# A change to a kernel

A Trainium2 kernel in raw Bass. Each change is traced through the code before it is run; then its result is given, and at the end why.

## The inputs

From the reference program:

~~~python
D_MODEL = 1024
BATCH = 1
SEQ = 256
DEPTH = 2
GRID_W = 64
CTX_LEN = 256
N_MIXERS = 2
N_A_LAYERS = (DEPTH + 1) // 2
N_B_LAYERS = DEPTH // 2
D_FF = 2816
N_MOD = 9
EPS = 1e-6
ROPE_BASE = 10000.0
Q_BLOCK = 128
NEG_INF = -1e30
A_HEADS = 8
A_HEAD_DIM = 64
A_V_DIM = 2 * A_HEAD_DIM
A_QKV_COLS = 3 * A_HEADS * A_V_DIM
A_WIDTH = A_HEADS * A_V_DIM
B_Q_HEADS = 16
B_KV_HEADS = 4
B_HEAD_DIM = 64
B_GROUP = B_Q_HEADS // B_KV_HEADS
B_QKV_COLS = (B_Q_HEADS + 2 * B_KV_HEADS) * B_HEAD_DIM
B_WIDTH = B_Q_HEADS * B_HEAD_DIM
WINDOW = 128
BAND_BLOCK = 128
HEAD_DIM = 64
NORM_EPS = 1e-6
RWKV_HEADS = 8
RWKV_WIDTH = RWKV_HEADS * HEAD_DIM
RWKV_DECAY_RANK = 64
RWKV_ICLR_RANK = 64
RWKV_GATE_RANK = 128
RWKV_GN_EPS = 64e-5
NSA_Q_HEADS = 8
NSA_KV_GROUPS = 2
NSA_CMP_LEN = 32
NSA_CMP_STRIDE = 16
NSA_CMP_HIDDEN = 256
NSA_SEL_BLOCK = 64
NSA_SEL_TOPN = 16
NSA_WINDOW = 512
NSA_FORCE_SCORE = 1e9
SWA_Q_HEADS = 8
SWA_KV_HEADS = 2
SWA_WINDOW = 128
REL_BUCKETS = 32
PEER_HEADS = 8
def setup_inputs(seed=0):
    out = dict(first_inputs(seed))
    for name, value in second_inputs(seed + 1).items():
        if name != "x":
            out[name + "_2"] = value
    return out
def setup_inputs(seed=0):
    import zlib
    import numpy as np
    out = dict(_drawn_inputs(seed))
    spreads = {}
    factors = {'b_q_gain': 6.371,
     'b_k_gain': 6.087,
     'b_sink': 8.0,
     'ln2_w_2': 3.203,
     'lnf_w_2': 2.844,
     'rwkv_k_k_2': 4.841,
     'rwkv_ln_w_2': 4.67,
     'rwkv_ln_b_2': 4.17,
     'nsa_pe_k_2': 7.796,
     'swa_sinks_2': 7.122}
    for name, (base, spread) in spreads.items():
        noise = np.random.default_rng([zlib.crc32(name.encode()), seed]).standard_normal(out[name].shape)
        drawn = base * np.exp(spread * noise) if base else spread * noise
        out[name] = __import__('jax').numpy.asarray(drawn.astype(out[name].dtype))
    for name, factor in factors.items():
        out[name] = (out[name] * factor).astype(out[name].dtype)
    return out
~~~

## The kernel

This version passes the check below. Parts that the changes do not touch are left out, as marked.

~~~python
import math
from contextlib import ExitStack
import numpy as np
import concourse.bass as bass
from concourse import mybir
P = 128
F32 = mybir.dt.float32
F32R = mybir.dt.float32r
U32 = mybir.dt.uint32
I32 = mybir.dt.int32
ALU = mybir.AluOpType
ACT = mybir.ActivationFunctionType
AX = mybir.AxisListType.X
D = 1024
DC = D // P
LAT, CTX = 256, 256
TOK = LAT + CTX
# ... lines 18 to 57 left out
    def add(name, layer, row, col, width=1):
# ... lines 59 to 96 left out
    for half in range(2):
# ... lines 98 to 187 left out
def constants():
# ... lines 189 to 198 left out
    rot = np.zeros((P, P))
    for m in range(P):
        if m % 32 < 16:
            rot[m + 16, m] = -1
        else:
            rot[m - 16, m] = 1
    put("rot", rot)
# ... lines 206 to 212 left out
    put("sin", np.sin(ang))
# ... lines 214 to 235 left out
    for n, last in enumerate((256, 128)):
        oh[t5_bucket(dist), n, np.arange(OH)] = 1
        oh[32, n] = np.where((dist >= 0) & (dist < last), 0, NEG)
# ... lines 239 to 241 left out
    def __init__(self, sem, unit=1):
        self.sem, self.unit, self.seen = sem, unit, {}
# ... lines 244 to 246 left out
class Ring:
    def __init__(self, full, free, bufs):
        self.full, self.free, self.bufs = full, free, bufs
        self.claimed, self.taken = 0, 0
    def given_back(self, n=1):
        return max(self.claimed + n - len(self.bufs), 0)
    def filled(self, n=1):
        return self.taken + n
    def coming(self):
        return self.bufs[self.claimed % len(self.bufs)]
    def claim(self):
        self.claimed += 1
        return self.bufs[(self.claimed - 1) % len(self.bufs)]
    def take(self):
        self.taken += 1
        return self.bufs[(self.taken - 1) % len(self.bufs)]
def model_kernel(nc, wstream, adastream, adafirst, cond, cond_cols, vecs, consts, onehots, tokens, peer_uv, out):
    ctx = ExitStack()
    with ctx:
        def sem(name):
            return ctx.enter_context(nc.semaphore(name))
# ... lines 268 to 271 left out
        def ring(name, bufs):
            return Ring(sem(name + "_full"), sem(name + "_free"), bufs)
# ... lines 274 to 303 left out
        ps = ctx.enter_context(nc.psum_tensor("ps", [P, 8, 512], F32))
        def const(name, i=0, w=None):
            at, width = CONST_AT[name]
            w = w or width
            return cst[:, at + i * w:at + (i + 1) * w]
# ... lines 309 to 311 left out
        ident, ones, bones = const("ident"), const("ones"), const("bones")
        eps = const("eps")
        class Carve:
            def __init__(self, at=0):
                self.at = at
            def __call__(self, *shape):
# ... lines 318 to 320 left out
                assert self.at <= ARENA, self.at
# ... lines 322 to 353 left out
        act_chain, dve_chain, pool_chain = sem("act_chain"), sem("dve_chain"), sem("pool_chain")
        D_ = ring("psd", [ps[:, i, :] for i in range(4)])
        A_ = ring("psa", [ps[:, 4 + i, :] for i in range(4)])
# ... lines 357 to 373 left out
        class Weights:
            def __init__(self, pe):
                self.pe, self.at, self.owed, self.tile, self.used = pe, 0, 0, None, 0
            def next(self, *key, width=1):
                while PLAN[self.at] in (None, "+"):
                    self.at += 1
                assert PLAN[self.at] == (*key, width), (PLAN[self.at], key, width)
                tile, b = divmod(self.at, W_TILE)
                if self.tile != tile:
                    self.wait_for(*key, width=width)
                    if self.tile is not None and self.tile not in ASIDE:
# ... lines 385 to 407 left out
            def close(self):
                if self.tile is not None:
# ... lines 410 to 412 left out
        def make_mm(pe, W):
            def mm(o, lhsT, rhs, start=True, stop=True, inc=None, **kw):
                ins = pe.matmul(o, lhsT, rhs, start=start, stop=stop, **kw)
                if inc is not None:
                    ins.then_inc(inc, 1)
                elif W.used and not start:
                    ins.then_inc(aside_used, 1)
                    W.used -= 1
                elif W.owed and not start:
                    ins.then_inc(w_free, 1)
                    W.owed -= 1
                return ins
            return mm
        def pe_project(pe, W, mm, name, l, cols, T, ring_of, src, parts_ready=False):
# ... lines 427 to 447 left out
        def dve_part(dve, step, k, T, square=square_of, summed=SUMMED):
# ... lines 449 to 461 left out
        def pe_parts(pe, mm, T, idle=0, square=square_of, summed=SUMMED):
# ... lines 463 to 470 left out
            if idle:
                pe.wait_ge(D_.free, D_.given_back())
                keep_on(pe, D_.coming(), idle)
# ... lines 474 to 505 left out
        def dve_residual(dve, step, m, l, which, T, last, nxt=None, square=square_of, summed=SUMMED):
# ... lines 507 to 513 left out
            if last:
# ... lines 515 to 539 left out
        def groups_of(name, layer, cols, col=0):
            first = PLAN.index((name, layer, 0, col, 1))
            assert first % W_TILE == 0
# ... lines 543 to 545 left out
        class SplitHi:
# ... lines 547 to 550 left out
            def ahead(self):
                if self.left:
# ... lines 553 to 557 left out
                    self.act.activation(hi, raw_group(g), ACT.Copy).then_inc(w_hi_ready.sem, 1)
        split_done = [0]
        class SplitLo:
# ... lines 561 to 564 left out
            def ahead(self):
                if self.left:
                    g = self.left.pop(0)
                    self.dve.wait_ge(w_hi_ready.sem, w_hi_ready.due(self.dve))
                    hi, lo = split_ring.bufs[split_done[0] % SPLITS]
# ... lines 570 to 577 left out
        class SplitWeights:
            def __init__(self, pe, W):
                self.pe, self.W, self.group, self.owed = pe, W, None, 0
            def next(self, *key, width=1):
# ... lines 582 to 584 left out
                assert PLAN[W.at] == (*key, width), (PLAN[W.at], key)
                group, b = divmod(W.at, GROUP)
                if self.group != group:
                    self.pe.wait_ge(split_ring.full, split_ring.filled())
                    self.bufs = split_ring.take()
                    if self.group is not None:
# ... lines 591 to 593 left out
                return [w[:, b * P:(b + width) * P] for w in self.bufs]
            def mm(self, o, pairs, start, stop, inc):
                for i, (a, b) in enumerate(pairs):
                    ins = self.pe.matmul(o, a, b, start=start and i == 0, stop=stop and i == len(pairs) - 1)
                if inc is not None:
                    ins.then_inc(inc, 1)
                elif self.owed and not start:
                    ins.then_inc(split_ring.free, 1)
                    self.owed -= 1
# ... lines 603 to 612 left out
        def pe_by_chunk(pe, SW, columns, T, key, before=lambda k: None, amid=lambda k: None, behind=lambda k: None, early=lambda: None):
# ... lines 614 to 687 left out
        def pe_strip_sum(pe, mm):
            pe.wait_ge(strip_copied.sem, strip_copied.due(pe))
            for half in range(2):
                mm(strip_bank[:, 2 * P + 2 * half:2 * P + 2 * half + 2], strip_parts[:, half * P:(half + 1) * P],
                   const("strips"), inc=strip_added.sem if half else None)
        def act_strip(act, step):
            act.wait_ge(strip_full.sem, strip_full.due(act))
            step(act.activation(strip_parts, strip_bank[:, 0:2 * P], ACT.Copy))
# ... lines 696 to 702 left out
        def pe_first_norm(pe, mm, T):
            def warm(n):
                for _ in range(n):
                    pe.matmul(D_.coming()[:, 0:P], ones, ones, start=True, stop=True)
# ... lines 707 to 744 left out
        def act_first_norm(act, step, groups, T):
# ... lines 746 to 748 left out
            def tokens(k):
# ... lines 750 to 752 left out
                act.activation(h_hi[:, k, 0:T], hT[:, k, 0:T], ACT.Copy).then_inc(h_hi_ready.sem, 1)
# ... lines 754 to 778 left out
        def dve_split_norm(dve, step, groups, l, sub, T, abreast=False):
# ... lines 780 to 804 left out
        def pe_ffn(pe, W, mm, which, l, T, idle=0, first=False):
# ... lines 806 to 846 left out
        def act_ffn(act, step, which, l, sub, T, following, first=False):
# ... lines 848 to 859 left out
            def hidden(j):
                act.wait_ge(raw_ready.sem, raw_ready.due(act))
                act.activation(hid_hi[:, j, 0:T], hid_raw[:, 0:T], ACT.Copy).then_inc(high_ready.sem, 1)
# ... lines 863 to 881 left out
        def dve_ffn(dve, step, which, l, sub, T, following, ada=(), nxt=None, first=False):
# ... lines 883 to 912 left out
        M = Carve(SPLIT_END)
        qT, kT = M(8, TOK), M(8, TOK)
        vA = M(4, D)
# ... lines 916 to 919 left out
        qn_ring = ring("qn", [hT[:, 6, i * LAT:(i + 1) * LAT] for i in range(2)])
        a_gain = small[:, 9:10]
        tmp_a, tmp_b = hT[:, 7, 0:LAT], hT[:, 7, LAT:TOK]
# ... lines 923 to 930 left out
        def pe_rot(pe, mm):
            pe.wait_ge(qn_ring.full, qn_ring.filled())
            qn = qn_ring.take()
            pe.wait_ge(D_.free, D_.given_back())
            mm(D_.claim()[:, 0:LAT], const("rot"), qn).then_inc(D_.full, 1)
        def act_squared(act, step, T):
# ... lines 937 to 941 left out
            act.activation(raw[:, 0:T], bank[:, 0:T], ACT.Copy).then_inc(raw_ring.full, 1)
# ... lines 943 to 954 left out
        def dve_normed(dve, step, out_, gain, T):
            dve.wait_ge(raw_ring.full, raw_ring.filled())
            dve.wait_ge(rs_ring.full, rs_ring.filled())
            dve.wait_ge(qn_ring.free, qn_ring.given_back())
            raw, r, qn = raw_ring.take(), rs_ring.take(), qn_ring.claim()
# ... lines 960 to 966 left out
            step(dve.tensor_tensor(out_[:, 0:LAT], qn, const("cos"), ALU.mult))
            dve.sem_inc(qn_ring.full, 1)
        def dve_turned(dve, step, out_):
            dve.wait_ge(D_.full, D_.filled())
            bank = D_.take()
            o = out_[:, 0:LAT]
            step(dve.tensor_tensor(tmp_a[:, 0:LAT], bank[:, 0:LAT], const("sin"), ALU.mult))
            dve.sem_inc(qn_ring.free, 1)
            dve.sem_inc(D_.free, 1)
            step(dve.tensor_tensor(o, o, tmp_a[:, 0:LAT], ALU.add))
# ... lines 977 to 985 left out
        def act_square_high(act):
            act.activation(sq_hi[:, :], sqh_ring.bufs[act_highs[0] % 2], ACT.Copy).then_inc(high_ready.sem, 1)
            act_highs[0] += 1
        def dve_square_low(dve, step):
            dve.wait_ge(high_ready.sem, high_ready.due(dve))
            sq = sqh_ring.bufs[dve_lows[0] % 2]
# ... lines 992 to 996 left out
        A_OUTS = [(qT[:, i], a_gain) for i in range(8)] + [(kT[:, i], v("a_k_gain")) for i in range(8)]
        def pe_a_qkv(pe, W, mm):
            SW = SplitWeights(pe, W)
            def values(half, ks, banks):
                for k in ks:
                    w = SW.next("a_w_qkv", 0, k * P, 2 * D + half * 512, width=4)
                    for t in range(4):
                        SW.mm(banks[t], three(h_parts(k, t * P, (t + 1) * P), w), k == 0, k == DC - 1,
                              D_.full if k == DC - 1 else None)
# ... lines 1006 to 1019 left out
            for i in range(2, A_COLS - 1):
                column(i, {1: lambda: pe_sum_parts(pe, first_sum)} if i == 2 else {})
                pe_sum_in_parts(pe)
                if i < A_COLS - 2:
                    pe_rot(pe, mm)
            values(0, range(DC), four_banks())
            column(A_COLS - 1, {2: lambda: pe_rot(pe, mm), 4: lambda: pe_rot(pe, mm)})
            pe_sum_in_parts(pe)
# ... lines 1028 to 1036 stand in the diff
            act.wait_ge(cst_loaded, 16)
            step(act.activation(bones_r[:, :], bones, ACT.Copy))
            for i in range(A_COLS):
                act_squared(act, step, TOK)
                if i:
                    act_root(act, step, TOK)
                act_square_high(act)
                for _ in range(1 if i < A_COLS - 2 else 5 if i == A_COLS - 2 else 0):
                    weights.ahead()
# ... lines 1046 to 1060 stand in the diff
            for i in range(last - 1):
                weights.ahead()
                dve_normed(dve, step, *A_OUTS[i], TOK)
                dve_square_low(dve, step)
                if 0 < i < last - 2:
                    dve_turned(dve, step, A_OUTS[i - 1][0])
            for _ in range(4):
                weights.ahead()
            values(0)
            weights.ahead()
            for i in (last - 3, last - 2):
                dve_turned(dve, step, A_OUTS[i][0])
            dve_normed(dve, step, *A_OUTS[last - 1], TOK)
# ... lines 1074 to 1083 stand in the diff
            step(dve.tensor_reduce(small[:, 2:4], prod.rearrange("p (a d) -> p a d", a=2), AX, ALU.add))
# ... lines 1085 to 1091 stand in the diff
            act.sem_inc(lam_exp.sem, 1)
        A_UNITS = [(h, q) for q in range(4) for h in range(A_HEADS)]
        LAG = 3
        U = Carve()
        a_probs = [U(2, TOK) for _ in range(3)]
        a_mixed = [U(TOK) for _ in range(3)]
        turned = [U(4, P) for _ in range(4)]
        nmax = U(8, 2)
        rsum = U(8, 2)
        assert U.at <= SPLIT_END
        a_banks = [ps[:, 0:2], ps[:, 2:4]]
        turn_banks = [ps[:, 4], ps[:, 5]]
        value_banks = [ps[:, 6], ps[:, 7]]
        class Attention:
            def __init__(self, name):
                self.scored, self.peaked, self.raised, self.even, self.turned, self.kept, self.valued, self.stored = (
                    sem(f"{name}_{k}") for k in
                    ("scored", "peaked", "raised", "even", "turned", "kept", "valued", "stored"))
        SA, SB, SN = Attention("a"), Attention("b"), Attention("n")
        def keys_of(q):
# ... lines 1112 to 1117 stand in the diff
                    k0, k1 = keys_of(q)
                    if i >= 2:
                        pe.wait_ge(SA.raised, i - 1)
                    s = a_banks[i % 2]
                    for c in range(2):
                        r = slice(c * HD, (c + 1) * HD)
                        mm(s[:, c, 0:k1 - k0], qT[r, h, q * P:(q + 1) * P], kT[r, h, k0:k1],
                           inc=SA.scored if c else None)
# ... lines 1126 to 1133 left out
                if i > LAG:
# ... lines 1135 to 1142 left out
                    for j in range(nk):
                        mm(o[:, 0:P], vA[:, k0 // P + j, h * P:(h + 1) * P], t[:, j, :], j == 0, j == nk - 1,
# ... lines 1145 to 1148 left out
        def pe_head_sum(pe, mm, h):
            if h < A_HEADS:
# ... lines 1151 to 1153 left out
                assert h >= 2 or bank is A_.bufs[h]
# ... lines 1155 to 1160 left out
        def act_a_attend(act, step):
            n = len(A_UNITS)
            for i in range(n + LAG):
                if i >= LAG:
# ... lines 1165 to 1168 left out
                    act.activation(turned[u % 4][:, 0:w // P, :],
                                   turn_banks[u % 2][:, 0:w].rearrange("p (a b) -> p a b", b=P),
                                   ACT.Copy).then_inc(SA.kept, 1)
# ... lines 1172 to 1221 left out
        def act_a_out(act, step):
            weights = SplitHi(act, with_next(groups_of("a_w_o", 0, D), ffn_groups("post", 0)), ahead=1)
            for h in range(A_HEADS + 1):
# ... lines 1225 to 1234 left out
                if h >= 1:
                    act.wait_ge(raw_ready.sem, raw_ready.due(act))
                    act.activation(h_hi[:, h - 1, :], oT[:, h - 1, :], ACT.Copy).then_inc(h_hi_ready.sem, 1)
# ... lines 1238 to 1279 left out
        assert N.at <= SPLIT_END
        B_PAIRS = [(u, q) for u in range(B_HEADS // 2) for q in range(QT)]
        KV_COLS = 256 // P
        B_OUTS = [(kB[:, i], v("b_k_gain"), TOK) for i in range(KV_COLS)] + [(qB[:, i], b_gain, LAT) for i in range(8)]
        DOUBLED_AT = (4, 5)
        def pe_b_qkv(pe, W, mm):
            SW = SplitWeights(pe, W)
            n = len(B_OUTS)
            def values(ks):
                for k in ks:
                    w = SW.next("b_w_qkv", 0, k * P, D + 256, width=2)
                    for t in range(4):
                        SW.mm(banks[t][:, 0:256], three(h_parts(k, t * P, (t + 1) * P), w), k == 0, k == DC - 1,
                              D_.full if k == DC - 1 else None)
            pe_split_project(pe, SW, "b_w_qkv", B_COLS[:2], TOK, A_, 2)
            pe_sum(pe, mm, TOK)
            for i in range(2, n):
                pe_split_project(pe, SW, "b_w_qkv", [B_COLS[i]], B_OUTS[i][2], A_)
                if i == n - 1:
                    pe_rot(pe, mm)
                    pe_sum(pe, mm, LAT)
                else:
                    pe_sum(pe, mm, B_OUTS[i - 1][2])
                    pe_rot(pe, mm)
                if i in DOUBLED_AT:
                    m = DOUBLED_AT.index(i)
                    pe.wait_ge(kb_ready.sem, kb_ready.due(pe))
                    for g in range(2):
                        pe.wait_ge(D_.free, D_.given_back())
                        mm(D_.claim(), const("sel", g, P)[g * HD:(g + 1) * HD, :], kB[g * HD:(g + 1) * HD, m, :]
                           ).then_inc(D_.full, 1)
            pe.wait_ge(D_.free, D_.given_back(4))
            banks = [D_.claim() for _ in range(4)]
            values(range(2))
            pe_sum(pe, mm, LAT)
            values(range(2, DC))
            pe_rot(pe, mm)
            pe_rot(pe, mm)
            SW.close()
        kb_ready = signal("kb_ready")
        def dve_b_qkv(dve, step):
            step(dve.tensor_scalar(b_gain, v("b_q_gain"), SCALE, None, ALU.mult))
            weights = dve_split_norm(dve, step, B_QKV, 1, 1, TOK)
            last = len(B_OUTS) - 1
            for i in range(last - 1):
                weights.ahead()
                if i >= 2:
                    dve_turned(dve, step, B_OUTS[i - 2][0])
# ... lines 1328 to 1336 left out
            assert not weights.left
            for i in (last - 3, last - 2):
                dve_turned(dve, step, B_OUTS[i][0])
            for i in (last - 1, last):
# ... lines 1341 to 1345 left out
            for i in (last - 1, last):
                dve_turned(dve, step, B_OUTS[i][0])
        def act_b_qkv(act, step):
# ... lines 1349 to 1355 left out
            assert not weights.left
# ... lines 1357 to 1389 left out
        def act_b_attend(act):
            n = len(B_PAIRS)
            for i in range(n + LAG):
                if i >= LAG:
                    u = i - LAG
                    act.wait_ge(SB.turned, u + 1)
                    act.activation(b_turned[u % 3], ps[:, 4:6].rearrange("p x (a b) -> p x a b", b=P),
                                   ACT.Copy).then_inc(SB.kept, 1)
# ... lines 1398 to 1404 left out
        def dve_b_attend(dve, step):
            step(dve.tensor_scalar(sink_neg, v("b_sink", 0, B_HEADS), -1.0, None, ALU.mult))
            n = len(B_PAIRS)
            for i in range(n + LAG + 2):
                if i < n:
# ... lines 1410 to 1414 left out
                    step(dve.tensor_tensor(s, s, const("window", q, TOK)[:, far].unsqueeze(1).to_broadcast([P, 2, P]),
# ... lines 1416 to 1514 left out
        def pe_rwkv_in(pe, W, mm, l):
# ... lines 1516 to 1543 left out
            pe.wait_ge(A_.free, A_.claimed)
            nsa_bank[l, 0] = A_.bufs[(A_.claimed + 3) % 4]
            nsa_columns[l] = NsaColumns(pe, W, mm, l)
            nsa_columns[l].early(DC)
        def act_rwkv_in(act, step, l):
# ... lines 1549 to 1557 left out
            for m in range(RC):
                act.wait_ge(A_.full, A_.filled())
                bank = A_.take()
                act.activation(gate[:, m], bank[:, 0:LAT], ACT.Copy).then_inc(A_.free, 1)
# ... lines 1562 to 1568 left out
            for m in range(RC):
                act.wait_ge(A_.full, A_.filled())
                bank = A_.take()
                step(act.activation(lcum[:, m], bank[:, 0:LAT], ACT.Copy))
# ... lines 1573 to 1577 left out
        def dve_rwkv_in(dve, step, l):
# ... lines 1579 to 1603 left out
            for m in range(RC):
                step(dve.tensor_tensor_scan(lcum[:, m], const("carry"), ld[:, m], 0.0, ALU.mult, ALU.add))
# ... lines 1606 to 1639 left out
            def step(self, bank):
                n, k = divmod(self.done, DC)
                self.done += 1
                self.mm(bank[:, 0:LAT], self.W.next("w_in", self.l, k * P, NSA_COLS[n]), hT[:, k, 0:LAT],
                        k == 0, k == DC - 1, N_.full if k == DC - 1 else None)
# ... lines 1645 to 1658 left out
        def three_of(ring_of, done):
            bufs = [None] * 3
            for j in range(3):
                bufs[(done + j) % 3] = ring_of.bufs[(done + 1 + j) % 4]
            rest = Ring(ring_of.full, ring_of.free, bufs)
            rest.claimed = rest.taken = done
            return rest
        def pe_rwkv_core(pe, W, mm, l):
            odd_at[l] = A_.claimed % 2
            fill = nsa_columns[l].early
            now = [D_]
            def gram(a, b, t):
                pe.wait_ge(D_.free, now[0].given_back(2))
                banks = [now[0].claim() for _ in range(2)]
                for u in range(4):
                    for c in range(2):
                        x = slice(t * P + c * CH, t * P + (c + 1) * CH)
                        for g, r in enumerate(ROWS):
                            mm(banks[g][ROWS[c], u * CH:(u + 1) * CH], a[r, u, x], b[r, u, x],
                               inc=D_.full if u == 3 and c else None)
            def gram_turned(a, b, t):
                pe.wait_ge(D_.free, now[0].given_back(2))
                banks = [now[0].claim() for _ in range(2)]
                for u in range(4):
                    for c in range(2):
                        x = slice(t * P + c * CH, t * P + (c + 1) * CH)
                        at = (u // 2 * 2 + c) * CH
                        for g, r in enumerate(ROWS):
                            mm(banks[g][ROWS[u % 2], at:at + CH], a[r, u, x], b[r, u, x],
# ... lines 1688 to 1709 left out
            def first(t):
                pe.wait_ge(A_.free, A_.given_back(2))
                banks = [A_.claim() for _ in range(2)]
                assert banks[0] is A_.bufs[0] or banks[0] is A_.bufs[2]
                for g in range(2):
                    pe.wait_ge(level_ready.sem, level_ready.due(pe))
                    for p in range(2):
                        for s, q in enumerate(ROWS):
                            for c, r in enumerate(ROWS):
                                mm(banks[s][r, (2 * g + p) * CH:(2 * g + p + 1) * CH], LTL[t][g][q, 2 * p + c, :],
# ... lines 1720 to 1731 left out
            now[0] = three_of(D_, D_.claimed)
            nsa_bank[l, 1] = nsa_bank[l, 2] = D_.coming()
            spare_free = D_.claimed - 3
# ... lines 1735 to 1738 left out
            for level in range(1, LEVELS):
# ... lines 1740 to 1745 left out
                for t in range(2):
                    pe.wait_ge(act_ready.sem, act_ready.due(pe))
                    for g in range(2):
                        by_rows(now[0], Y[t][g], lambda u, c, r: XT[t][g][r, u, :])
                        added[t] = now[0].claimed
# ... lines 1751 to 1763 left out
            for t in range(2):
                pe.wait_ge(D_.free, added[t])
                pe.wait_ge(A_.free, A_.given_back(2))
                banks = [A_.claim() for _ in range(2)]
                for u in range(4):
                    for g in range(2):
                        f = slice((2 * u + g) * HD, (2 * u + g + 1) * HD)
                        for c, r in enumerate(ROWS):
                            mm(banks[c][ROWS[g], u * CH:(u + 1) * CH], atok[r, t, f], XT[t][g][r, u, :],
# ... lines 1773 to 1777 left out
            D_.claimed = now[0].claimed
            assert nsa_columns[l].done == CORE_COLS * DC
        def act_rwkv_core(act, step, l):
            def tokens(dst):
                for t in range(2):
                    act.wait_ge(A_.full, A_.filled())
                    bank = A_.take()
                    act.activation(dst[:, t], bank, ACT.Copy).then_inc(A_.free, 1)
            def rows_out(dst, ready=None):
                act.wait_ge(A_.full, A_.filled())
                bank = A_.take()
                ins = act.activation(dst, bank[:, 0:4 * CH].rearrange("p (u j) -> p u j", j=CH), ACT.Copy)
# ... lines 1790 to 1799 left out
            def nsa_query(n):
                act.wait_ge(N_.full, l * len(NSA_COLS) + n + 1)
                act.activation(fN[:, n, :], nsa_bank[l, n][:, 0:LAT], ACT.Copy, scale=SCALE).then_inc(N_.free, 1)
# ... lines 1803 to 1805 left out
            for level in range(1, LEVELS):
                for t in range(2):
                    act.wait_ge(A_.full, A_.filled())
                    bank = A_.take()
                    step(act.activation(pair(X, t), bank, ACT.Copy))
                    act.sem_inc(A_.free, 1)
                    act.sem_inc(turned_ready.sem, 1)
                for t in range(2):
                    act.wait_ge(A_.full, A_.filled(2))
                    at = 4 + A_.bufs.index(A_.take())
                    A_.take()
                    step(act.activation(pair(Y, t).rearrange("p (a s j) -> p a s j", s=2, j=CH),
                                        ps[:, at:at + 2, 0:4 * CH].rearrange("p s (a j) -> p a s j", j=CH), ACT.Copy))
# ... lines 1819 to 1826 left out
            for t in range(2):
                for c in range(2):
                    act.wait_ge(A_.full, A_.filled())
                    bank = A_.take()
                    act.activation(xat[:, :, t, c * CH:(c + 1) * CH],
                                   bank[:, 0:4 * CH].rearrange("p (u j) -> p u j", j=CH), ACT.Copy).then_inc(A_.free, 1)
# ... lines 1833 to 1835 left out
        def dve_rwkv_core(dve, step, l):
# ... lines 1837 to 1845 left out
            def masked(dst, mask):
                return masked_by(dst, const(mask))
            def masked_wide(dst, mask):
                dve.wait_ge(D_.full, now[0].filled())
                wide = [P, 4, 2, CH]
                return dve.tensor_tensor(
                    dst.rearrange("p u (c j) -> p u c j", j=CH),
                    rows_of(now[0].take()).unsqueeze(2).to_broadcast(wide),
                    const(mask).rearrange("p (c j) -> p c j", j=CH).unsqueeze(1).to_broadcast(wide), ALU.mult)
# ... lines 1855 to 1857 left out
            def level_of(t, g, level):
                return dve.tensor_tensor(LTL[t][g], LT[t][g], four(const("level", level, CH)), ALU.mult)
            for two in (CHAINS[:2], CHAINS[2:]):
                marks = [step.mark(masked_by(XT[t][g], const("level", 0, CH))) for t, g in two]
                for i, (t, g) in enumerate(two):
                    step.reached(marks[i])
                    dve.sem_inc(D_.free, 1)
                    marks[i] = step.mark(dve.tensor_tensor(XT[t][g], XT[t][g], four(const("same")), ALU.add))
# ... lines 1866 to 1897 left out
        def pe_rwkv_out(pe, W, mm, l):
            project = nsa_columns[l].project
            for c in range(LAT // CH):
                t, r = c // 2, ROWS[c % 2]
                if c:
                    pe.wait_ge(mix_ready.sem, mix_ready.due(pe))
                    pe.wait_ge(D_.free, D_.given_back(2))
                    banks = [D_.claim() for _ in range(2)]
                    for u in range(4):
                        for g, q in enumerate(ROWS):
                            mm(banks[g][r, u * HD:(u + 1) * HD], xat[q, u, t, r], state[c - 1][q, u, :],
# ... lines 1909 to 1923 left out
            banks = y_banks_of[l] = []
            for m in range(RC):
                pe.wait_ge(D_.free, D_.given_back())
                bank = D_.claim()
                banks.append(bank)
                for t in range(2):
# ... lines 1930 to 1933 left out
                    for c in range(max(2 * t, 1), 2 * t + 2):
                        for hh, q in enumerate(ROWS):
                            last = c == 2 * t + 1
                            mm(bank[q, c * CH:(c + 1) * CH], state[c - 1][q, m, :], rt[q, m, c * CH:(c + 1) * CH],
                               False, last, D_.full if last and t and hh else None)
            project(4)
            for m in range(RC):
                pe.wait_ge(mix_ready.sem, mix_ready.due(pe))
                mm(banks[m][:, LAT:2 * LAT], const("centre"), y_[:, m], inc=centred.sem)
# ... lines 1943 to 2041 left out
        def pe_doubled(pe, mm, l, cols):
            for i in cols:
                pe.wait_ge(N_.free, l * len(NSA_COLS) + RC + i + 1)
                for g in range(2):
                    pe.wait_ge(D_.free, D_.given_back())
                    r = ROWS[g]
                    mm(D_.claim()[:, 0:LAT], const("sel", g, P)[r, :], fN[r, RC + i, :]).then_inc(D_.full, 1)
        def pe_nsa_in(pe, W, mm, l):
# ... lines 2050 to 2066 left out
            def values(banks, c, width, ks, full, weights=W.next):
                for k in ks:
                    w = weights("w_in", l, k * P, c, width=width)
                    for t in range(2):
                        mm(banks[t][:, 0:width * P], hT[:, k, t * P:(t + 1) * P], w, k == 0, k == DC - 1,
                           full if k == DC - 1 else None)
# ... lines 2073 to 2091 left out
            banks = [D_.claim() for _ in range(2)]
# ... lines 2093 to 2099 left out
        def act_nsa_in(act, step, l):
# ... lines 2101 to 2116 left out
            for t in range(2):
                act.wait_ge(K_.full, K_.filled())
                act.activation(vsw[:, t, 0, :], K_.take()[:, 0:P], ACT.Copy).then_inc(K_.free, 1)
# ... lines 2120 to 2123 left out
        def dve_offsets(dve, step, l, n):
# ... lines 2125 to 2127 left out
            banks = [D_.take()[:, 0:LAT].rearrange("p (c l x) -> p c l x", l=8, x=2) for _ in range(2)]
            for par in range(2):
                r = slice(par * HD, (par + 1) * HD)
                for a in range(2):
                    pos = v(("pe_k", "pe_v")[n], l * 16 + a * 8, 8)[r, :]
                    for g in range(2):
                        o = zpe[r, n, a * 8:(a + 1) * 8, g, 0:N_CMP].rearrange("p l c -> p c l")
                        ins = dve.tensor_tensor(o, banks[g][r, a:a + N_CMP, :, par],
# ... lines 2136 to 2158 left out
        def pe_cmp_swa(pe, W, mm, l):
            pe.wait_ge(kcmp_ready.sem, kcmp_ready.due(pe))
            for q in range(QT):
                pe.wait_ge(D_.free, D_.given_back(2))
                banks = [D_.claim() for _ in range(2)]
                for u in range(4):
                    for half, r in enumerate(ROWS):
                        mm(banks[half][:, u * N_CMP:(u + 1) * N_CMP], fN[r, u, q * P:(q + 1) * P],
# ... lines 2167 to 2177 left out
            banks = [D_.claim() for _ in range(2)]
            for k in range(DC):
                w = W.next("w_in", l, k * P, IN["sv"])
                for t in range(2):
                    mm(banks[t][:, 0:P], hT[:, k, t * P:(t + 1) * P], w, k == 0, k == DC - 1,
                       D_.full if k == DC - 1 else None)
            pe.wait_ge(mix_ready.sem, mix_ready.due(pe))
            for g in range(2):
                pe.wait_ge(D_.free, D_.given_back())
                mm(D_.claim()[:, 0:LAT], const("sel", g, P)[ROWS[g], :], fS[ROWS[g], 4, :]).then_inc(D_.full, 1)
        def act_nsa_cmp(act, step):
            for q in range(QT):
# ... lines 2190 to 2192 left out
                for half in range(2):
                    act.wait_ge(A_.full, A_.filled())
                    bank = A_.take()
                    step(act.activation(pcT[0:N_CMP, q, 4 * half:4 * half + 4, :],
                                        bank[0:N_CMP, :].rearrange("p (a b) -> p a b", b=P), ACT.Copy))
                    act.sem_inc(A_.free, 1)
                act.sem_inc(to_dve.sem, 1)
        def dve_cmp_swa(dve, step):
# ... lines 2201 to 2205 left out
            for q in range(QT):
                mask = const("cmp", q, N_CMP).unsqueeze(1).to_broadcast([P, 4, N_CMP])
# ... lines 2208 to 2248 left out
        def pe_rel(pe, W, mm, l):
# ... lines 2250 to 2266 left out
            for i in range(n + LAG + 1):
# ... lines 2268 to 2291 left out
                if i > LAG:
                    w = i - LAG - 1
                    kind, u, q = N_PAIRS[w]
                    values, cmp = values_in[kind], kind == "nsa"
# ... lines 2296 to 2305 left out
                    for b, (j, k) in enumerate(blocks):
                        last = b == len(blocks) - 1
                        for x in range(2):
                            mm(n_values[x * HD:(x + 1) * HD, 0:P], values[j][:, k, f], t[:, x, b, :], not cmp and b == 0,
                               last, SN.valued if last and x else None)
            assert place[0] == A_STEPS
        GATE_KEPT_AT = (1, 3, 5, 7, 9, 11, 15)
        def act_rel(act, l):
            n = len(N_PAIRS)
            base = l * n
            def gate_kept(m):
                act.wait_ge(F_.full, F_.filled())
                act.activation(gate_a[:, m, :], F_.take()[:, 0:LAT], ACT.Copy).then_inc(F_.free, 1)
            for i in range(n + LAG):
                if i >= LAG:
# ... lines 2321 to 2324 left out
                    act.activation(n_turned[w % 3][:, :, 0:nb, :],
                                   ps[:, 4:6, 0:nb * P].rearrange("p x (a b) -> p x a b", b=P),
                                   ACT.Copy).then_inc(SN.kept, 1)
                if i in GATE_KEPT_AT:
                    gate_kept(GATE_KEPT_AT.index(i))
                if i > n:
                    act.wait_ge(SN.even, base + n)
                    for k in range(4 * (i - n - 1), 4 * (i - n)):
                        act.activation(z_hi[:, k], hT[:, k, 0:LAT], ACT.Copy).then_inc(h_hi_ready.sem, 1)
# ... lines 2334 to 2404 left out
        assert 2 * DC * TOK == B0 + DC * LAT
# ... lines 2406 to 2421 left out
        def pe_merge(pe, W, mm, l):
# ... lines 2423 to 2447 left out
            banks = [D_.claim() for _ in range(2)]
            for k in range(DC):
                pe.wait_ge(h_ready.sem, h_ready.due(pe))
                for m, bank in enumerate(banks):
# ... lines 2452 to 2509 left out
        def act_merge(act, step, l):
            weights = SplitHi(act, merge_groups(l), ahead=1)
            for n, (whole, hi, _) in enumerate(TO_SPLIT):
                act.activation(hi, whole, ACT.Copy).then_inc(h_hi_ready.sem, 1)
                for _ in range(GROUPS_BEHIND.get(n, 0)):
                    weights.ahead()
            for n in range(N_MERGE + 1):
# ... lines 2517 to 2528 left out
                if n and n % 3 == 0:
                    m = n // 3 - 1
                    act.wait_ge(raw_ready.sem, raw_ready.due(act))
                    act.activation(merged_hi[:, m], merged[:, m], ACT.Copy).then_inc(h_hi_ready.sem, 1)
            def scaled(k, seg):
                act.wait_ge(res_ready.sem, res_ready.due(act))
                act.activation(hT[:, k, seg], xT[:, k, seg], ACT.Copy,
# ... lines 2536 to 2547 left out
            for x in range(2):
                act.wait_ge(A_.full, A_.filled())
                bank = A_.take()
                step(act.activation(subs[0][:, 0, x * NKEYS:(x + 1) * NKEYS], bank[:, 0:P], ACT.Copy))
# ... lines 2552 to 2564 left out
            step(act.activation(subs[1][:, 0, :], bank[:, 0:LAT], ACT.Copy))
            act.sem_inc(A_.free, 1)
        def dve_merge(dve, step, l):
            weights = SplitLo(dve, step, merge_groups(l), ahead=1)
            for n, (whole, hi, lo) in enumerate(TO_SPLIT):
                dve.wait_ge(h_hi_ready.sem, h_hi_ready.due(dve))
                ins = dve.tensor_tensor(lo, whole, hi.bitcast(F32), ALU.subtract)
                if whole is TO_SPLIT[-1][0]:
# ... lines 2573 to 2665 left out
        HEADS = [(t, h) for t in range(QT) for h in range(PEER_H)]
# ... lines 2667 to 2763 left out
        def act_peer_query(act, step, w=LAT):
# ... lines 2765 to 2768 left out
            step(act.activation(qc[:, 0:w], bank[:, 0:w], ACT.Copy))
            act.sem_inc(A_.free, 1)
            act.sem_inc(q_ring.full, 1)
        def act_peer_subs(act, step, h, x):
# ... lines 2773 to 2775 left out
            for t in range(QT):
                step(act.activation(subs[t][:, h, x * NKEYS:(x + 1) * NKEYS], bank[:, t * P:(t + 1) * P], ACT.Copy))
# ... lines 2778 to 2784 left out
        def act_peer(act, step, l):
            for h in range(AHEAD):
# ... lines 2787 to 2789 left out
                if h == 0:
                    for t in range(QT):
                        for half in range(2):
                            act.wait_ge(A_.full, A_.filled())
                            bank = A_.take()
                            step(act.activation(ztok[:, t, half * 512:(half + 1) * 512], bank, ACT.Copy,
# ... lines 2796 to 2801 left out
            for i, (t, h) in enumerate(HEADS):
# ... lines 2803 to 2808 left out
                for s in range(h * PEER_K, (h + 1) * PEER_K):
# ... lines 2810 to 2814 left out
                    step(act.activation(a[:, 1:2], a[:, 0:1], ACT.Copy, scale=gates_p[:, t, s:s + 1]))
                    if n >= DIAGS:
                        act.wait_ge(row_free, n - DIAGS + 1)
                    act.activation(diag[n % DIAGS], ident, ACT.Copy, scale=a[:, 1:2]).then_inc(diag_ready.sem, 1)
# ... lines 2819 to 2866 left out
        def dve_numbers(dve, step, t, h, first, n, width, known=0):
# ... lines 2868 to 2873 left out
            step(dve.tensor_tensor(one, digit[:, :, some].unsqueeze(3).to_broadcast(sq),
                                   const("iota")[:, 0:width].unsqueeze(1).unsqueeze(1).to_broadcast(sq), ALU.is_equal))
# ... lines 2876 to 2923 left out
        def dve_peer_out(dve, step, t, done, l=None):
# ... lines 2925 to 2933 left out
        def dve_peer(dve, step, l, base):
# ... lines 2935 to 2937 left out
            searched, coming = 1, dve_experts(dve, step, l, *HEADS[1])
            for i, (t, h) in enumerate(HEADS):
# ... lines 2940 to 2944 left out
                for s in range(h * PEER_K, (h + 1) * PEER_K):
# ... lines 2946 to 2952 left out
                    for _ in range(2 if searched == 1 else 1):
                        if searched < len(HEADS) and n - base > PEER_K * max(searched - 2, 0):
                            if next(coming, "done") == "done":
                                searched += 1
                                coming = dve_experts(dve, step, l, *HEADS[searched]) if searched < len(HEADS) else None
                if (t, h) == (1, 1):
                    dve_peer_out(dve, step, 0, base + SLOTS)
            dve_peer_out(dve, step, 1, base + N_SLOTS, l)
        block = ctx.enter_context(nc.Block())
# ... lines 2962 to 2968 stand in the diff
        def _(pe):
            W = Weights(pe)
            mm = make_mm(pe, W)
            def b_out():
                pe_bias(pe, mm)
                SW = SplitWeights(pe, W)
                pe.wait_ge(D_.free, D_.given_back())
                keep_on(pe, D_.coming(), 4)
# ... lines 2977 to 3003 left out
            stages.append(lambda: None)
            for n, s in enumerate(stages):
# ... lines 3006 to 3008 left out
                if n not in RUN_ON:
                    end_phase(pe)
        @block.scalar
        def _(act):
            step = Stepper(act, act_chain)
            def b_out():
                weights = SplitHi(act, with_next(groups_of("b_w_o", 0, D), ffn_groups("post", 1)), ahead=1)
                for k in range(DC):
                    act.activation(h_hi[:, k, 0:LAT], oB[:, k, :], ACT.Copy).then_inc(h_hi_ready.sem, 1)
                    if k in (1, 3, 5):
                        weights.ahead()
                def scaled(k):
                    act.activation(hT[:, k, 0:LAT], xT[:, k, 0:LAT], ACT.Copy, scale=mod[:, 1, 7 * DC + k, 0:1])
                for m in range(DC):
                    weights.ahead()
                    if m:
                        act_part(act, m - 1, LAT, b_square)
                    if m >= 3:
                        scaled(m - 3)
                scaled(DC - 3)
                act_part(act, DC - 1, LAT, b_square)
                scaled(DC - 2)
# ... lines 3031 to 3037 stand in the diff
                lambda: act_ffn(act, step, "pre", 1, 0, TOK, B_QKV),
                lambda: act_b_qkv(act, step),
                lambda: act_b_attend(act),
                b_out,
                lambda: act_ffn(act, step, "post", 1, 2, LAT, None),
            ]
            for l in range(2):
# ... lines 3045 to 3054 left out
            stages.append(lambda: None)
            for n, s in enumerate(stages):
                s()
                if n not in RUN_ON:
                    end_phase(act)
        @block.vector
        def _(dve):
# ... lines 3062 to 3097 left out
            stages.append(lambda: dve_last_norm(dve))
            for n, s in enumerate(stages):
                s()
                if n not in RUN_ON:
                    end_phase(dve)
        @block.gpsimd
        def _(pool):
# ... lines 3105 to 3107 left out
            for n in range(N_STAGES):
# ... lines 3109 to 3130 left out
                if n not in RUN_ON:
                    end_phase(pool)
        @block.sync
        def _(sp):
# ... lines 3135 to 3179 left out
            sp.wait_ge(phase_done, 4 * max(phases.values()))
            sp.dma_start(out[:, 1, :], ztok[:, 1, :]).then_inc(out_done.sem, 16)
            sp.wait_ge(out_done.sem, 32)
def pack(inputs):
# ... lines 3184 to 3216 left out
    for k in ("a_w_qkv", "a_w_o", "b_w_qkv", "b_w_o"):
        assert arrays[k].shape[0] == 1
# ... lines 3219 to 3254 left out
~~~

## The check

Each version is built for the chip and then run in the instruction-level simulator with its race detector on. The run must end, and the outputs must be finite and agree with the reference within bounds. A version can fail by a data race, a semaphore race, a deadlock, NaN or inf, wrong values, a read of memory that it has not written, or a refusal by the build. The simulator fills memory that was never written with NaN and refuses most reads of bytes that still belong to an earlier tile. The race detector takes semaphore waits and drains, with what follows from them, as order. Queue order serves between TensorE's matmuls and transposes, except in the row-tile case below; on another engine it does not order a compute instruction's write after an earlier compute instruction's read, whatever the distance. It also counts as data races, when nothing orders them, two engines on one PSUM bank and 32-partition quadrant, reads included; two matmuls from different row tiles of one tiling mode into one bank and quadrant; and two Pool instructions in which different Q7 cores both read or both write the same 16 partitions, the cores being counted from each operand's start partition. A wait on an engine's compute instruction covers its earlier compute instructions. Most reads of SBUF or PSUM bytes last written under another tensor's name are refused, padding included.

## Change 1, to the kernel above

~~~diff
--- before.py
+++ after.py
@@ -1028,9 +1028,14 @@
             banks = four_banks()
             values(1, range(2), banks)
             pe_sum_in_parts(pe)
-            values(1, range(2, DC), banks)
-            pe_rot(pe, mm)
-            pe_rot(pe, mm)
+            pe.wait_ge(A_.free, A_.given_back(2))
+            for i in range(2):
+                late_bank.append(A_.bufs[(A_.claimed + i) % 4])
+                values(1, range(2 + 2 * i, 4 + 2 * i), banks)
+                pe.wait_ge(qn_ring.full, qn_ring.filled())
+                mm(late_bank[i][:, 0:LAT], const("rot"), qn_ring.take()).then_inc(late_rot, 1)
+            values(1, range(6, DC), banks)
+            values_claimed.append(D_.claimed)
             SW.close()
         def act_a_qkv(act, step):
             weights = act_split_norm(act, A_QKV, 0, 1, TOK)
@@ -1046,15 +1051,20 @@
             act_root(act, step, TOK)
             weights.ahead()
             assert not weights.left
+            act_lambda(act, step)
+            act.wait_ge(D_.full, values_claimed[0])
+            for t in (2, 3):
+                act.activation(vA[:, t, 512:1024], D_.bufs[t], ACT.Copy).then_inc(D_.free, 1)
         def dve_a_qkv(dve, step):
             dve.wait_ge(cst_loaded, 16)
             step(dve.tensor_scalar(a_gain, v("a_q_gain"), SCALE, None, ALU.mult))
             step(dve.tensor_scalar(small[:, 1:2], v("a_subln"), 1.0 - LAM_INIT, None, ALU.mult))
             weights = dve_split_norm(dve, step, A_QKV, 0, 1, TOK)
-            def values(half):
-                for t in range(4):
+            def values(half, own=4):
+                for t in range(own):
                     dve.wait_ge(D_.full, D_.filled())
                     bank = D_.take()
+                    assert bank is D_.bufs[t] or own == 4
                     dve.tensor_copy(vA[:, t, half * 512:(half + 1) * 512], bank).then_inc(D_.free, 1)
             last = A_COLS - 1
             dve_square_low(dve, step)
@@ -1074,10 +1084,13 @@
             dve_square_low(dve, step)
             dve_normed(dve, step, *A_OUTS[last], TOK)
             weights.ahead()
-            values(1)
-            dve_turned(dve, step, A_OUTS[last - 1][0])
-            dve_turned(dve, step, A_OUTS[last][0])
             assert not weights.left
+            for i in range(2):
+                o = A_OUTS[last - 1 + i][0][:, 0:LAT]
+                dve.wait_ge(late_rot, i + 1)
+                step(dve.tensor_tensor(tmp_a[:, 0:LAT], late_bank[i][:, 0:LAT], const("sin"), ALU.mult))
+                dve.sem_inc(qn_ring.free, 1)
+                step(dve.tensor_tensor(o, o, tmp_a[:, 0:LAT], ALU.add))
             prod = tmp_b[:, 0:2 * HD]
             lam4 = v("lambda", 0, 4 * HD).rearrange("p (a b d) -> p a b d", a=2, b=2)
             step(dve.tensor_tensor(prod.rearrange("p (a d) -> p a d", a=2), lam4[:, :, 0, :], lam4[:, :, 1, :], ALU.mult))
@@ -1085,7 +1098,11 @@
             dve.sem_inc(lam_sum.sem, 1)
             dve.wait_ge(lam_exp.sem, lam_exp.due(dve))
             step(dve.tensor_scalar(small[:, 0:1], small[:, 5:6], small[:, 4:5], -LAM_INIT, ALU.subtract, ALU.add))
+            values(1, 2)
+            for _ in range(2):
+                D_.take()
         lam_sum, lam_exp = signal("lam_sum"), signal("lam_exp")
+        late_rot, late_bank, values_claimed = sem("late_rot"), [], []
         def act_lambda(act, step):
             act.wait_ge(lam_sum.sem, lam_sum.due(act))
             step(act.activation(small[:, 4:6], small[:, 2:4], ACT.Exp))
@@ -1112,6 +1129,7 @@
             return (0, TOK) if q < QT else (LAT, TOK)
         def pe_a_attend(pe, W, mm):
             n = len(A_UNITS)
+            pe.wait_ge(D_.free, D_.claimed)
             for i in range(n + LAG + 1):
                 if i < n:
                     h, q = A_UNITS[i]
@@ -2962,7 +2980,7 @@
         GATHER_STAGE = 17
         SPLIT_STAGES = (1, 3, 4, 5, 6, 8, 9, 16, 24)
         N_STAGES = 10 + 2 * 8 + 1
-        RUN_ON = (0, 2, 3, 4, 16, 24, 12, 13, 20, 21)
+        RUN_ON = (0, 1, 2, 3, 4, 16, 24, 12, 13, 20, 21)
         phases_before = [sum(n not in RUN_ON for n in range(m)) for m in range(N_STAGES)]
         out_done = signal("out_done", 16)
         @block.tensor
@@ -3031,7 +3049,7 @@
                 act_parts(act, step, LAT)
             stages = [
                 lambda: act_ffn(act, step, "pre", 0, 0, TOK, A_QKV, True),
-                lambda: (act_a_qkv(act, step), act_lambda(act, step)),
+                lambda: act_a_qkv(act, step),
                 lambda: act_a_attend(act, step),
                 lambda: act_a_out(act, step),
                 lambda: act_ffn(act, step, "post", 0, 2, TOK, ffn_groups("pre", 1)),
~~~

### Trace

1. Hunks in order.
 - pe_a_qkv: the last two `pe_rot` calls (D_ banks) become matmuls into `late_bank`, two A_ banks that are not claimed, between slices of `values(1, ...)`. They increment `late_rot`. `values_claimed` records `D_.claimed`.
 - act_a_qkv: `act_lambda` moves in; ACT copies `D_.bufs[2]` and `D_.bufs[3]` into `vA[:, t, 512:1024]`.
 - dve_a_qkv: `values` gains `own` and an assert; the last two turns read `late_bank`; `values(1, 2)` moves to the end with two bare `D_.take()`.
 - New semaphore `late_rot` and two lists.
 - pe_a_attend: `pe.wait_ge(D_.free, D_.claimed)`.
 - `RUN_ON` gains 1, so `end_phase` goes after stage 1; the ACT stage list follows.

2. Late banks: can PE overwrite an A_ bank still being read? Let N be `A_.claimed`. The wait is for `max(N + 2 - 4, 0)` = N-2 frees. The chosen slots are N%4 and (N+1)%4, last used by claims N-4 and N-3 (0-based), both among the first N-2. The two newest claims, N-2 and N-1, sit in the other slots. ACT may still read those, but in different banks. Closed by `A_.given_back(2)`.

3. Does a rot matmul disturb the open accumulation in the D_ banks? The Trainium skill's PSUM page says `first_mm` clears bits over one bank and the written quadrants. The rot writes A_ banks 4 to 7 of `ps`, the values use 0 to 3. No overlap. `mm` with `start=True` and no `inc` takes neither the `W.used` nor the `W.owed` branch, so `then_inc(late_rot, 1)` is its only increment. Its shape and operands match those of `pe_rot`.

4. Matmul slices: k covers 0-1, then 2-3 (i=0), 4-5 (i=1), 6-7. All eight chunks are in plan order; `start` is at k=0 only, and D_.full rises at k=7 only. The chains are complete.

5. Deadlock question over `qn_ring`, two buffers. The DVE order is turns of last-3 and last-2, `dve_normed` for last-1, `dve_square_low`, `dve_normed` for last, `weights.ahead()`, then the waits on `late_rot`. Claim 16 needs 14 returns, and `dve_turned` has made 14 by then. The PE wait for fill 15 needs normed(last-1), and that for fill 16 needs normed(last), whose sum PE issued before the slices. Neither normed call waits on `late_rot`.

6. Can the split weights starve PE? ACT's last `weights.ahead()` comes after the last `act_root`, and the root depends on the earlier `pe_sum_in_parts`. If that split needs a buffer back, PE gives groups back as it starts later slices, and its waits on qn need only work before that split. GROUP and SPLITS are left out, but the printed order has no back edge from `late_rot` to a split: DVE's last `ahead` also precedes its first `late_rot` wait.

7. ACT then waits in `act_lambda` for `lam_sum`, which DVE raises after the late turns. DVE waits for `lam_exp`, which ACT raises before its D_ wait. DVE then evacuates banks 0 and 1. PE waits on neither of these inside stage 1, so the chain ends.

8. Bank identity: `four_banks` claims four D_ slots, and ACT uses `D_.bufs[2]` and `[3]`, right only if the first claim lands on slot 0. In this stage the claims before are 12 + 2 rots and 4 for values(0), 18 in all, so the preceding stages must have claimed 2 modulo 4. Those lines are left out. `assert bank is D_.bufs[t] or own == 4` would stop the trace on a misalignment; nothing printed shows one.

9. Fill and free counts. `values_claimed[0]` equals all D_ claims so far, each with one D_.full increment, so ACT's wait means all four value banks are finished. DVE waits at claimed-3 and claimed-2, raised in t order. DVE takes 4 and frees 2, ACT frees 2: the total agrees. ACT and DVE now raise D_.free concurrently. Could a wait be met by either? ACT's frees begin only after all value matmuls; the next wait, in pe_a_attend, needs the full total, hence every increment. No semaphore race follows. ACT's and DVE's banks also differ: 2, 3 against 0, 1.

10. `late_bank` and `values_claimed` are filled while the tensor block is traced, before scalar and vector; `nsa_bank` already flows from PE code to ACT code the same way. They are closures defined before any call.

11. D_ claims drop by two for all later stages. Pairs of adjacent banks keep their parity. `three_of` works modulo 4 from `done`, and the assert in `first` concerns A_, whose count is unchanged. Other alignment users are left out.

12. Barrier removed after stage 1: who orders stage 2? Unit 0 scores go to `ps[:, 0:2]`, unit 1 to `ps[:, 2:4]`, with no `raised` wait. The new wait needs the last D_.free of both ACT and DVE. DVE's last instructions are copies 0 and 1, after the final `o` additions into kT[:, 6] and kT[:, 7]; ACT's are copies 2 and 3. By the check, a wait on a compute instruction covers earlier compute instructions of that engine, so qT, kT, vA and every A_ bank read are ordered before PE goes on.

13. Arena aliasing: `U = Carve()` lays a_probs, nmax and the rest over the h parts. Could ACT or DVE overwrite them while PE reads? PE's first `SA.scored` comes from a matmul after all projections; the tensor engine page says matmuls complete in program order. DVE and ACT attention work on that data follows scored and peaked. The scored wait also carries the D_.free order, so DVE and ACT are ordered against each other's stage 1 accesses. The first DVE and ACT lines of attention are left out, but they consume the scores.

14. Banks 4 to 7 as turn and value banks: PE writes them later than the step 12 wait, so after DVE's reads of `late_bank` and ACT's reads of sums.

15. Sync and Pool: `phases_before[2]` falls from 1 to 0, so anything gated on the end of stage 1 starts earlier. Stages 2 to 4 already ran on, and `end_phase` is skipped on all engines under the same test, so counts agree. The DMA lines using these counts are left out.

16. Weighing: the riskiest new access is PE's stage 2 scores and the arena reuse without a barrier, closed by `pe.wait_ge(D_.free, D_.claimed)` with the copies placed last on DVE and ACT. The remaining risks are the alignment of step 8 and DMA gating of step 15, neither shown faulty. The forecast is a pass.

Verdict before the run: it passes the check (chance of passing: 75 in 100).

### Result

The version passed the check.

## Why change 1 passed

A near version failed with a data race:

~~~text
PsumBankConflict: PSUM bank conflict (core 0): PE WRITE(ps) and the earlier DVE READ(ps) both use PSUM bank 4, partitions 0-31, and nothing orders them: the earlier instruction is DVE instruction #583 and engine PE is only synchronized with DVE instructions through #581.
Prior Instruction I-30746 : DVE TensorTensor wait:S[late_rot]>=1 out=[dt.float32@hT_set+3584:[[4096, 128], [1, 256]]] in=[dt.float32@ps_set+2048:[[4096, 128], [1, 256]], dt.float32@cst_set+1156:[[3408, 128], [1, 256]]] op=AluOpType.mult  update:S[dve_chain]++1
[cut]
~~~

From that version to this one:

~~~diff
--- before.py
+++ after.py
@@ -1029,10 +1029,10 @@
             values(1, range(2), banks)
             pe_sum_in_parts(pe)
-            pe.wait_ge(A_.free, A_.given_back())
+            pe.wait_ge(A_.free, A_.given_back(2))
             for i in range(2):
+                late_bank.append(A_.bufs[(A_.claimed + i) % 4])
                 values(1, range(2 + 2 * i, 4 + 2 * i), banks)
                 pe.wait_ge(qn_ring.full, qn_ring.filled())
-                mm(A_.coming()[:, i * LAT:(i + 1) * LAT], const("rot"), qn_ring.take()).then_inc(late_rot, 1)
-            late_bank.append(A_.coming())
+                mm(late_bank[i][:, 0:LAT], const("rot"), qn_ring.take()).then_inc(late_rot, 1)
             values(1, range(6, DC), banks)
             values_claimed.append(D_.claimed)
@@ -1089,5 +1089,5 @@
                 o = A_OUTS[last - 1 + i][0][:, 0:LAT]
                 dve.wait_ge(late_rot, i + 1)
-                step(dve.tensor_tensor(tmp_a[:, 0:LAT], late_bank[0][:, i * LAT:(i + 1) * LAT], const("sin"), ALU.mult))
+                step(dve.tensor_tensor(tmp_a[:, 0:LAT], late_bank[i][:, 0:LAT], const("sin"), ALU.mult))
                 dve.sem_inc(qn_ring.free, 1)
                 step(dve.tensor_tensor(o, o, tmp_a[:, 0:LAT], ALU.add))
~~~

The likeliest break was the last two rotations, with PE writing while DVE still reads. PE issues rot 0, then a values slice, then rot 1. Rot 1 waits only on `qn_ring.full`, which the last `dve_normed` raises before DVE starts its `late_rot` reads, so nothing orders it after DVE's read of rot 0.

In the near version both rots went to halves of one bank, `A_.coming()[:, i * LAT:(i + 1) * LAT]`. The diff shows this, and the message names the read: DVE TensorTensor I-30746, waiting `late_rot>=1`, reads `ps_set+2048`. 2048 / 512 is bank 4, `A_.bufs[0]`. PE is synchronized only through DVE #581, and the read is #583. The printed part of the message does not name the PE write; among the printed lines only rot 1 fits, since `late_rot` orders rot 0 before that read and the value slices go to D_ banks. The attention writes come after `pe.wait_ge(D_.free, D_.claimed)`, which covers that read.

The columns are disjoint, but the deciding rule, from the check and the PSUM skill page, goes by bank and quadrant.

The passing version takes `late_bank.append(A_.bufs[(A_.claimed + i) % 4])`, two different banks, and DVE reads `late_bank[i]`. The wait for `A_.given_back(2)` frees orders both after their earlier readers. Later stages are held by the `D_.free` wait, whose last increments follow DVE's late reads.

On a chip. No chip run of this version is shown, and a pass in the simulator leaves that open.

The trace in hindsight. The recounts agree: N-2 frees in step 2, 14 returns for claim 16 in step 5, 18 D_ claims in step 8, waits at claimed-3 and claimed-2 in step 9. Step 12 decided the removed barrier, and step 2 the reuse of earlier A_ banks.

The trace missed the hazard between rot 1 and DVE's read of rot 0. Step 2 names the two slots but never asks why two banks are needed. Steps 6, 8, 11, 13 and 15 rest in part on left-out lines. The pass settles, for the simulator, the bank alignment doubt of step 8 and the DMA gating doubt of step 15.

To carry over. When one engine writes two results into PSUM while another engine reads the first, with no wait between, check that they lie in different banks or quadrants; disjoint columns of one bank are not enough.
